# A change to a kernel

A Trainium2 kernel in raw Bass. Each change is traced through the code before it is run; then its result is given, and at the end why.

## The inputs

From the reference program:

~~~python
D_MODEL = 1024
BATCH = 1
SEQ = 512
DEPTH = 1
D_MIX = D_MODEL
D_CONF = D_MIX // 4
D_ATT = D_MIX // 4
D_SC = D_MIX // 4
D_POOL = D_MIX - D_CONF - D_ATT - D_SC
HEAD_DIM = 64
N_ATT_HEADS = D_ATT // HEAD_DIM
CONF_KERNEL = 31
SC_KERNEL = 3
POOL_WINDOWS = (2, 4, 8, 16)
N_POOL_GROUPS = len(POOL_WINDOWS)
POOL_GROUP_DIM = D_POOL // N_POOL_GROUPS
D_FF = 4 * D_MODEL
D_PLE = 256
Q_BLOCK = 128
EPS = 1e-6
SPLITS = (2 * D_CONF, D_ATT, D_ATT, D_ATT, N_ATT_HEADS, D_SC, D_SC, D_SC, D_POOL)
D_IN = sum(SPLITS)
SPLIT_IDX = tuple(int(s) for s in np.cumsum(SPLITS)[:-1])
HQ_A = 8
HKV_A = 2
DH_A = 64
WINDOW = 128
BLOCK_A = 128
H_B = 4
DK_B = 128
DV_B = 256
GK_RANK = 16
GATE_NORMALIZER = 16.0
CHUNK_B = 64
SUB_B = 16
D_FF_2 = 2816
CONV_W = 3
QA_W = HQ_A * DH_A
KVA_W = HKV_A * DH_A
QKB_W = H_B * DK_B
VB_W = H_B * DV_B
SPLITS_2 = (QA_W, KVA_W, KVA_W, QKB_W, QKB_W, VB_W, VB_W, GK_RANK, D_MODEL, D_MODEL)
_drawn_inputs = setup_inputs
def setup_inputs(seed=0):
    out = dict(first_inputs(seed))
    for name, value in second_inputs(seed + 1).items():
        if name != "x":
            out[name + "_2"] = value
    return out
def setup_inputs(seed=0):
    import zlib
    import numpy as np
    out = dict(_drawn_inputs(seed))
    spreads = {}
    factors = {'b_forget': 8.0,
     'conf_ln_g': 3.285,
     'conf_ln_b': 8.0,
     'pool_scale': 2.877,
     'g_ple_pre': 5.432,
     'ln_mix_g_2': 3.074,
     'q_norm_g_2': 8.0,
     'k_norm_g_2': 8.0,
     'sinks_2': 200.0,
     'b_gk_2': 7.726,
     'gla_norm_g_2': 7.176,
     'ln_ffn_g_2': 2.71,
     'conv_b_2': 8.0}
    for name, (base, spread) in spreads.items():
        noise = np.random.default_rng([zlib.crc32(name.encode()), seed]).standard_normal(out[name].shape)
        drawn = base * np.exp(spread * noise) if base else spread * noise
        out[name] = jnp.asarray(drawn.astype(out[name].dtype))
    for name, factor in factors.items():
        out[name] = (out[name] * factor).astype(out[name].dtype)
    return out
~~~

## The kernel

This version passes the check below. Parts that the changes do not touch are left out, as marked.

~~~python
import concourse.bass as bass
from concourse import mybir
from contextlib import ExitStack
import numpy as np
F32 = mybir.dt.float32
F32R = mybir.dt.float32r
I32 = mybir.dt.int32
U32 = mybir.dt.uint32
ACT = mybir.ActivationFunctionType
ALU = mybir.AluOpType
AX = mybir.AxisListType
T = 512
EPS = 1e-6
NEG = -1e30
CH = 8
NRAW = 3
NW = 4
AHEAD = 3
NBLK = 1864
STOP = 0
TAPGAP = 3
POOLED = (0, 1, 2, 3, 4, 5, 6, 7)
ATTGAP = 4
WING = 4
LVA = 6
LVB = 3
CONST_COLS = {}
PARAM_COLS = {}
def _layout(table, spec):
    at = 0
    for name, n in spec:
        table[name] = (at, at + n)
        at += n
    return at
N_CONST = _layout(CONST_COLS, [("ident", 128), ("causal", 512), ("band", 256), ("reset", 512),
                               ("level", 7 * 64), ("warm", 32), ("inv", 2), ("half", 2), ("one", 1)])
N_PARAM = _layout(PARAM_COLS, [("g_mix_pre", 8), ("g_mix_post", 8), ("g_mlp_pre", 8), ("g_mlp_post", 8),
# ... lines 38 to 44 left out
    def put(name, a):
        lo, hi = CONST_COLS[name]
        c[:, lo:hi] = a
# ... lines 48 to 70 left out
class Queue:
    ENGINES = ("pe", "act", "dve", "pool", "sp")
    def __init__(self):
        self.q = {e: [] for e in self.ENGINES}
        self.n = {e: 0 for e in self.ENGINES}
        self.dmas = {}
    def op(self, e, fn, waits, mark=True):
        flat = []
        def walk(w):
            if w is None:
                return
            if isinstance(w, list):
                for x in w:
                    walk(x)
            else:
                flat.append(w)
# ... lines 87 to 93 left out
    def dma(self, fn, sem, waits):
        self.dmas[sem] = self.dmas.get(sem, 0) + 16
        self.op("sp", fn, waits, mark=False)
        flat, f, _ = self.q["sp"][-1]
        self.q["sp"][-1] = (flat, f, (sem, 16))
        return (sem, self.dmas[sem])
    def play(self, e, eng, sems):
        seen = {}
        for waits, fn, inc in self.q[e]:
            for s, v in waits:
                if seen.get(s, 0) < v:
                    eng.wait_ge(sems[s], v)
                    seen[s] = v
            ins = fn(eng)
            if inc:
                ins.then_inc(sems[inc[0]], inc[1])
def block(name, r0, c0, nr=128, nc=128):
    return ((0, 0, name, r0, nr, c0, nc),)
class Net:
    def __init__(self, nc, dram, psum):
        self.nc = nc
        self.dram = dram
        self.k = Queue()
        self.bank = psum[:4]
        self.misc = psum[4:]
        self.gfree = [[] for _ in range(4)]
        self.mfree = [[] for _ in range(4)]
        self.turn = 0
        self.plan = []
        self.rel = {}
        self.conv = {}
        self.loaded = {}
        self.sides = []
        self.inside = False
        self.onpool = ()
        self.nrcol = 0
        self.gprev = None
        self.top = 1152
        f = self.fixed
        self.H = f("H", [128, 8, T])
        self.AH = f("AH", [128, 8, T], F32R)
        self.AL = f("AL", [128, 8, T], F32R)
        self.WR = f("WR", [128, NRAW, CH * 128])
        self.WH = f("WH", [128, NW, CH * 128], F32R)
        self.WL = f("WL", [128, NW, CH * 128], F32R)
        self.C = f("C", [128, N_CONST])
        self.PM = f("PM", [128, N_PARAM])
        self.GKU = f("GKU", [16, 512])
        self.NR = f("NR", [128, 448])
        self.base = self.top
    def fixed(self, name, shape, dt=F32):
        n = int(np.prod(shape[1:])) * 4
        t = self.nc.alloc_sbuf_tensor_at(name, shape, dt, offset=self.top)
        self.top += (n + 31) // 32 * 32
        return t
    def at(self, name, kb, shape, dt=F32):
        return self.nc.alloc_sbuf_tensor_at(name, shape, dt, offset=self.base + int(kb * 1024))
    def V(self, fn, *w):
        return self.k.op("dve", fn, w)
    def A(self, fn, *w):
        return self.k.op("act", fn, w)
    def G(self, fn, *w):
        self.gprev = self.k.op("pool", fn, w + (self.gprev,))
        return self.gprev
    def mm(self, out, l, r, start, stop, *w, mark=False, skip=False):
        return self.k.op("pe", lambda e: e.matmul(out, l, r, start=start, stop=stop, skip_group_check=skip), w, mark)
    def c(self, name):
        a, b = CONST_COLS[name]
        return self.C[:, a:b]
    def p(self, name, i=0, n=1, rows=128):
        a = PARAM_COLS[name][0] + i
        return self.PM[0:rows, a:a + n]
    def tt(self, eng, out, a, b, op, *w):
        return eng(lambda e: e.tensor_tensor(out, a, b, op), *w)
    def stt(self, out, a, s, b, op0, op1, *w):
        return self.V(lambda e: e.scalar_tensor_tensor(out, a, s, b, op0, op1), *w)
    def ts(self, out, a, s1, s2, op0, op1, *w):
        if s2 is None:
            return self.V(lambda e: e.tensor_scalar(out, a, s1, None, op0), *w)
        return self.V(lambda e: e.tensor_scalar(out, a, s1, s2, op0, op1), *w)
    def act(self, out, a, func, *w, scale=1.0, bias=0.0, acc=None):
        if acc is not None:
            return self.A(lambda e: e.activation(out, a, func, bias=bias, scale=scale, accum_out=acc), *w)
        return self.A(lambda e: e.activation(out, a, func, bias=bias, scale=scale), *w)
    def galloc(self):
        i = next(j % 4 for j in range(self.turn, self.turn + 4) if self.gfree[j % 4] is not None)
        self.turn = (i + 1) % 4
        w = self.gfree[i]
        self.gfree[i] = None
        return i, self.bank[i], w
    def gdone(self, i, *t):
        self.gfree[i] = list(t)
    def malloc(self, i):
        w = self.mfree[i]
        return self.misc[i], w
    def mdone(self, i, *t):
        self.mfree[i] = list(t)
    def load(self, c):
        if c * CH >= NBLK:
            return
        sl = c % NRAW
        out = self.WR[:, sl, :]
        self.loaded[c] = self.k.dma(lambda e: e.dma_start(out, self.dram["ws"][c]), f"w{sl}", [self.conv.get(c - NRAW)])
    def convert(self, c):
        if c * CH >= NBLK:
            return
        raw, hi, lo = self.WR[:, c % NRAW, :], self.WH[:, c % NW, :], self.WL[:, c % NW, :]
        t1 = self.act(hi, raw, ACT.Copy, self.loaded[c], self.rel.get(c - NW))
        t2 = self.tt(self.G if c % 8 in self.onpool else self.V, lo, raw, hi.bitcast(F32), ALU.subtract, t1, self.rel.get(c - NW))
        self.conv[c] = [t1, t2]
        self.load(c + NRAW)
    def weight(self, spec, n=1):
        i = len(self.plan)
        if i % CH == 0:
            self.convert(i // CH + AHEAD)
        self.plan.extend(spec if n > 1 else [spec])
        c, o = i // CH, (i % CH) * 128
        assert o + 128 * n <= CH * 128
        last = (i + n) % CH == 0
        a, b = o, o + 128 * n
        return (self.WH[:, c % NW, a:b], self.WL[:, c % NW, a:b], self.conv[c],
                c if last else None)
    def product(self, P, w, x, first, last, waits, mark, M=None):
        wh, wl, wt, c = w
        xh, xl, xt = x
        if M is not None:
            wh, wl = wh[:, M[0]:M[1]], wl[:, M[0]:M[1]]
        self.mm(P, wh, xh, first, False, wt, xt, waits)
        self.mm(P, wh, xl, False, False)
        t = self.mm(P, wl, xh, False, last, mark=mark or c is not None)
        if c is not None:
            self.rel[c] = t
        self.tick()
        return t
    def tile(self, specs, acts, M=128):
        i, P, w = self.galloc()
        n = len(specs)
        for j in range(n):
            t = self.product(P[0:M, :], self.weight(specs[j]), acts[j], j == 0, j == n - 1, w if j == 0 else [],
                             j == n - 1, None if M == 128 else (0, M))
        return i, P, t
    def group(self, specs, acts, hook=None):
        got = [self.galloc() for _ in specs]
        n = len(acts)
        full = [None] * len(specs)
        for j in range(n):
            for m in range(len(specs)):
                full[m] = self.product(got[m][1][:], self.weight(specs[m][j]), acts[j], j == 0, j == n - 1,
                                       got[m][2] if j == 0 else [], j == n - 1)
            if hook:
                hook(j)
        return [(got[m][0], got[m][1], full[m]) for m in range(len(specs))]
    def tokens(self, name, c0, nb, acts):
        got = [self.galloc() for _ in range(2)]
        full = [None] * 4
        W = 128 * nb
        for kt in range(8):
# ... lines 251 to 253 left out
            for n in range(4):
                P = got[n // 2][1][:, 256 * (n % 2):256 * (n % 2) + W]
# ... lines 256 to 258 left out
                full[n] = self.mm(P, xh[:, s], wl, False, kt == 7, mark=kt == 7 or (c is not None and n == 3), skip=True)
            if c is not None:
                self.rel[c] = full[3]
            for _ in range(nb):
                self.tick()
        return [(got[n // 2][0], got[n // 2][1][:, 256 * (n % 2):256 * (n % 2) + W], full[n // 2 * 2 + 1]) for n in range(4)]
    def rsqrt(self, ps, n, scale, *w):
        a = self.nrcol
        self.nrcol += 3 * n
        assert self.nrcol <= 424
        v, y, u = (self.NR[:, a + i * n:a + (i + 1) * n] for i in range(3))
        tv = self.ts(v, ps, scale, EPS, ALU.mult, ALU.add, *w)
        t = self.ts(u.bitcast(I32), v.bitcast(I32), 1, None, ALU.logical_shift_right, None, tv)
        t = self.ts(y.bitcast(I32), u.bitcast(I32), -1.0, float(0x5F3759DF), ALU.mult, ALU.add, t)
        for _ in range(3):
            t = self.stt(u, y, -0.5, y, ALU.mult, ALU.mult, t)
            t = self.tt(self.V, u, u, v, ALU.mult, t)
            t = self.stt(y, u, 1.5, y, ALU.add, ALU.mult, t)
        return y, t, tv
    def spread(self, P, r, *w):
        for n in range(4):
            t = self.mm(P[:, 128 * n:128 * n + 128], r[:, n:n + 1].broadcast_to([128, 128]), self.c("ident"),
                        True, True, *(w if n == 0 else ()), mark=n == 3)
        return t
    def squares(self, SQ):
        net = self
        class S:
            def __init__(s):
                s.P, s.w = net.malloc(0)
                s.n = 0
                s.queue = []
                s.slot = [[], []]
            def add(s, src, *w):
                i = s.n % 2
                s.n += 1
                sq = SQ[:, i, :]
                s.queue.append((s.n - 1, sq, i, None))
                t = net.act(sq, src, ACT.Square, *w, s.slot[i])
                s.queue[-1] = (s.n - 1, sq, i, t)
                return t
            def flush(s, last=False):
                for m, sq, i, t in s.queue:
                    for n in range(4):
                        s.t = net.mm(s.P[:, n:n + 1], sq[:, 128 * n:128 * n + 128], net.c("one"), m == 0 and n == 0,
                                     n == 3 and last, s.w if m == 0 else [], t, mark=n == 3, skip=True)
                    s.slot[i] = [s.t]
                s.queue = []
        return S()
    def beside(self, g):
        self.sides.append([g, 1])
    def tick(self):
        if self.inside:
            return
        for s in list(self.sides):
            s[1] -= 1
            if s[1] <= 0:
                self.piece(s)
    def piece(self, s):
        self.inside = True
        n = next(s[0], None)
        self.inside = False
        if n is None:
            self.sides.remove(s)
        else:
            s[1] = n
    def finish(self, until=None):
        while self.sides and not (until and until()):
            for s in list(self.sides):
                self.piece(s)
    def split(self, P, t, hi, lo, scale=None):
        t1 = self.act(hi, P, ACT.Copy, t, scale=1.0 if scale is None else scale)
        if scale is None:
            return self.tt(self.V, lo, P, hi.bitcast(F32), ALU.subtract, t1)
        return self.stt(lo, P, scale, hi.bitcast(F32), ALU.mult, ALU.subtract, t1)
    def head(self, g, ready, SQ, specs, RBC):
        sq = self.squares(SQ)
        acts = []
        def make(m):
            hi, h = self.AH[:, m, :], self.H[:, m, :]
            t = ready(m)
            return t, self.act(hi, h, ACT.Copy, t, scale=self.p(g, m))
        def rest(m, t, t1):
            hi, lo, h = self.AH[:, m, :], self.AL[:, m, :], self.H[:, m, :]
            t2 = self.stt(lo, h, self.p(g, m), hi.bitcast(F32), ALU.mult, ALU.subtract, t1)
            sq.add(h, t)
            acts.append((hi, lo, [t1, t2]))
        ahead = [make(0), make(1)]
        rest(0, *ahead[0])
        rest(1, *ahead[1])
        ahead = make(2)
        got = [self.galloc() for _ in range(3)]
        full = [None] * 3
        for j in range(8):
            for m in range(3):
                full[m] = self.product(got[m][1][:], self.weight(specs[m][j]), acts[j], j == 0, j == 7,
                                       got[m][2] if j == 0 else [], j == 7)
            sq.flush(last=False)
            if j < 6:
                nxt = make(j + 3) if j < 5 else None
                rest(j + 2, *ahead)
                ahead = nxt
        sq.flush(last=True)
        r, tr, tv = self.rsqrt(sq.P[:, 0:4], 4, 1.0 / 1024, sq.t)
        self.mdone(0, tv)
        out = [(got[m][0], got[m][1], full[m]) for m in range(3)]
        out.append(self.tile(specs[3], acts))
        B, w = self.malloc(1)
        tb = self.spread(B, r, tr, w)
        t = self.act(RBC[:], B[:], ACT.Copy, tb)
        self.mdone(1, t)
        return acts, r, tr, t, out
    def post(self, g, Y, yt, sq, TR, fill=()):
        fill = list(fill) + [lambda: None] * 2
        sq.flush(last=True)
        r, tr, tv = self.rsqrt(sq.P[:, 0:4], 4, 1.0 / 1024, sq.t)
        self.mdone(0, tv)
        fill[0]()
        B, w = self.malloc(1)
        tb = self.spread(B, r, tr, w)
        fill[1]()
        free = [[], []]
        def ready(m):
            u, h = TR[:, m % 2, :], self.H[:, m, :]
            t = self.stt(u, Y[:, m, :], self.p(g, m), B[:], ALU.mult, ALU.mult, tb, yt[m], free[m % 2])
            t2 = self.tt(self.G if m % 2 else self.V, h, h, u, ALU.add, t)
            free[m % 2] = [t2]
            if m == 7:
                self.mdone(1, t)
            return t2
        return ready
    def emit(self):
        d, k = self.dram, self.k
# ... lines 391 to 411 left out
        ready = self.mixer1(lambda m: [tx[m // 2], tp])
# ... lines 413 to 422 left out
    def mixer1(self, ready):
        at = self.at
        RBC = at("RBC1", 0, [128, T])
        BH = at("BH", 2, [128, 8, T], F32R)
        BL = at("BL", 18, [128, 8, T], F32R)
        UP = at("UP", 34, [128, 2, 30 + T])
        ACC = at("ACC", 38.5, [128, 2, T])
        SG = at("SG", 42.5, [128, 2, T])
        QA = at("QAUG", 46.5, [66, 4, T])
        KA = at("KAUG", 54.5, [66, 4, T])
        V4 = at("V4", 62.5, [128, 4, 256])
        SB = at("SB1", 66.5, [128, 2, T])
        PB = at("PB1", 70.5, [128, 2, T])
        PT = at("PT1", 74.5, [128, 2, T])
        FX = at("FX", 66.5, [4, 5, T])
        SC = at("SC", 78.5, [128, 3, T])
        SU = at("SU", 84.5, [128, 2 + T])
        PV = at("PV", 86.75, [128, 16 + T])
        S2 = at("S2", 89, [128, 16 + T])
        S4 = at("S4", 91.25, [128, 16 + T])
        DD = at("DD", 114.5, [128, 2, T])
        DH = at("DH", 94.5, [128, 2, T], F32R)
        DL = at("DL", 98.5, [128, 2, T], F32R)
        CHh = at("CHh", 102.5, [128, 2, T], F32R)
        CLl = at("CLl", 106.5, [128, 2, T], F32R)
        SQ = at("SQ1", 110.5, [128, 2, T])
        ST = at("ST1", 38.25, [128, 64])
        Y = at("Y1", 78.5, [128, 8, T])
        TR = at("TR1", 66.5, [128, 2, T])
        name = "w_in"
# ... lines 453 to 456 left out
        z3 = self.G(lambda e: e.memset(PV[:, 0:16], 0.0))
        z4 = self.G(lambda e: e.memset(QA[64:66, :, :], 1.0))
        z5 = self.G(lambda e: e.memset(KA[64:66, :, :], 1.0))
        z6 = self.G(lambda e: e.memset(FX[:, 4, :], 0.0))
        tiles = [fm(512), fm(640), fm(768), fm(896)]
        acts, r, tr, trb, out = self.head("g_mix_pre", ready, SQ, tiles, RBC)
        qk = []
        for q, (D, j) in enumerate(((QA, 0), (QA, 1), (KA, 0), (KA, 1))):
            i, P, t = out[q]
            for g in range(2):
                ps, rb, o = P[64 * g:64 * g + 64, :], RBC[64 * g:64 * g + 64, :], D[0:64, 2 * j + g, :]
                if q < 2:
                    t3 = self.stt(o, ps, 0.125, rb, ALU.mult, ALU.mult, t, trb)
                else:
                    t3 = self.tt(self.V, o, ps, rb, ALU.mult, t, trb)
                qk.append(t3)
            self.gdone(i, t3)
        vt = []
        for n, (i, P, t) in enumerate(self.tokens(name, 1024, 2, acts)):
            t = self.act(V4[:, n, :], P, ACT.Copy, t, tr, scale=r[:, n:n + 1])
            self.gdone(i, t)
            vt.append(t)
        self.onpool = POOLED
        spec = tuple((0, 4 * j, name, 128 * j, 128, 1280, 4) for j in range(8))
        i, P, w = self.galloc()
# ... lines 482 to 503 left out
        for j in range(2):
            i, P, t = self.tile(fm(256 + 128 * j), acts)
# ... lines 506 to 510 left out
        for j in range(2):
            i, P, t = self.tile(fm(128 * j), acts)
# ... lines 513 to 515 left out
        def conformer():
# ... lines 517 to 558 left out
            for m in range(2):
                i, P, t = self.tile([block("w_conf_pw", 128 * j, 128 * m) for j in range(2)], cs)
# ... lines 561 to 564 left out
        def attention():
# ... lines 566 to 568 left out
            U = len(units)
            for u in range(U + 2):
                if u < U:
                    h, n = units[u]
                    ab = u % 2
                    W = 128 * (n + 1)
# ... lines 575 to 603 left out
                if 1 <= u <= U:
# ... lines 605 to 612 left out
                    W = 128 * (n + 1)
# ... lines 614 to 620 left out
        for j in range(2):
            i, P, t = self.tile(fm(1284 + 768 + 128 * j), acts)
# ... lines 623 to 635 left out
            D = DD[:, j, :]
# ... lines 637 to 648 left out
        def pooled():
            for j in range(2):
                spec = ((0, 0, "w_pool", 128 * j, 64, 0, 64), (64, 64, "w_pool", 128 * j + 64, 64, 0, 64))
                i, P, t = self.tile([spec], [dd[j]])
                bt[6 + j] = self.split(P[:], t, BH[:, 6 + j, :], BL[:, 6 + j, :], scale=self.p("pool_scale", j))
                self.gdone(i, bt[6 + j])
        free = []
        for j in range(2):
            i, P, t = self.tile(fm(1284 + 512 + 128 * j), acts)
# ... lines 658 to 660 left out
            i, P, t = self.tile(fm(1284 + 128 * j), acts)
# ... lines 662 to 665 left out
            for q in (1, 2):
                t1 = self.stt(a, SU[:, q:q + T], self.p("w_sc", 3 * j + q), a, ALU.mult, ALU.add, t1)
            t1 = self.tt(self.G, a, a, RBC[:], ALU.mult, t1)
            i, P, t = self.tile(fm(1284 + 256 + 128 * j), acts)
            y = SC[:, 2, :]
# ... lines 671 to 680 left out
        def part(order, first):
            mix = [(BH[:, q, :], BL[:, q, :], bt[q]) for q in order]
            for m in range(8):
                i, P, t = self.tile([block("w_out", 128 * q, 128 * m) for q in order], mix)
                if first:
                    Yt[m] = self.act(Y[:, m, :], P[:], ACT.Copy, t)
                else:
                    Yt[m] = self.tt(self.V, Y[:, m, :], Y[:, m, :], P[:], ALU.add, t, Yt[m])
                self.gdone(i, Yt[m])
                if not first:
                    sq.flush()
                    sq.add(Y[:, m, :], Yt[m])
        part([6, 7, 4, 5], True)
        self.finish()
        self.onpool = ()
        sq = self.squares(SQ)
        part([2, 3, 0, 1], False)
        self.mixed = bt
        return self.post("g_mix_post", Y, Yt, sq, TR)
    def mlp1(self, ready):
        at = self.at
        RBC = at("RBC2", 0, [128, T])
        R2 = at("R2", 2, [128, T])
        FH = at("FH", 4, [128, 16, T], F32R)
        FL = at("FL", 36, [128, 16, T], F32R)
        Y = at("Y2", 68, [128, 8, T])
        TB = at("TB", 84, [128, 2, T])
        UB = at("UB", 88, [128, 2, T])
        PH = at("PH", 92, [128, 2, T], F32R)
        PL = at("PL", 96, [128, 2, T], F32R)
        PR = at("PR", 100, [128, 2, T])
        SQ = at("SQ2", 104, [128, 2, T])
        TR = at("TR2", 108, [128, 2, T])
        PJ = at("PJ", 4, [128, 8, T])
        tpl = self.k.dma(lambda e: e.dma_start(PR[:], self.dram["pT"]), "pl", [self.mixed])
        fu = lambda f: [block("w_up", 128 * j, 128 * f) for j in range(8)]
        acts, r, tr, trb, out = self.head("g_mlp_pre", ready, SQ, [fu(f) for f in range(4)], RBC)
        tr2 = self.tt(self.G, R2[:], RBC[:], RBC[:], ALU.mult, trb)
        th = self.act(PH[:], PR[:], ACT.Copy, tpl)
        tl = self.tt(self.V, PL[:], PR[:], PH[:].bitcast(F32), ALU.subtract, th)
        ple = [(PH[:, j, :], PL[:, j, :], [th, tl]) for j in range(2)]
        ft = [None] * 32
        fread = {}
        slot = [[], []]
        def up(f, i, P, t):
            s = f % 2
            tb, ub = TB[:, s, :], UB[:, s, :]
            t = self.act(tb, P[:], ACT.Relu, t, slot[s])
            self.gdone(i, t)
            t = self.tt(self.G, ub, tb, tb, ALU.mult, t, slot[s])
            hi, lo = FH[:, f % 16, :], FL[:, f % 16, :]
            t1 = self.act(hi, ub, ACT.Copy, t, fread.get(f - 16))
            t2 = self.tt(self.V, lo, ub, hi.bitcast(F32), ALU.subtract, t1)
            slot[s] = [t2]
            ft[f] = (hi, lo, [t1, t2])
        for f in range(4):
            up(f, *out[f])
        for f in range(4, 8):
            up(f, *self.tile(fu(f), acts))
        sq = None
        yt = [None] * 8
        def down(g):
            for m in range(8):
                i, P, t = self.tile([block("w_down", 128 * f, 128 * m) for f in range(8 * g, 8 * g + 8)], ft[8 * g:8 * g + 8])
                for f in range(8 * g, 8 * g + 8):
                    fread[f] = t
                y = Y[:, m, :]
                if g == 0:
                    yt[m] = self.V(lambda e, y=y, P=P: e.tensor_copy(y, P[:]), t)
                else:
                    yt[m] = self.tt(self.V, y, y, P[:], ALU.add, t, yt[m])
                self.gdone(i, yt[m])
                if g == 3:
                    yt[m] = self.tt(self.V, y, y, R2[:], ALU.mult, yt[m], tr2)
                    sq.flush()
                    sq.add(y, yt[m])
        for g in range(1, 4):
            for f in range(8 * g, 8 * g + 8):
                up(f, *self.tile(fu(f), acts))
            down(g - 1)
        sq = self.squares(SQ)
        down(3)
        pj = [None] * 8
        def proj(ms):
            for m in ms:
                i, P, t = self.tile([block("w_ple_proj", 128 * j, 128 * m) for j in range(2)], ple)
                pj[m] = self.act(PJ[:, m, :], P[:], ACT.Copy, t)
                self.gdone(i, pj[m])
        proj(range(0, 4))
        ready = self.post("g_mlp_post", Y, yt, sq, TR, [lambda: proj(range(4, 6)), lambda: proj(range(6, 8))])
        fg = lambda m: [block("w_ple_gate", 128 * j, 128 * m) for j in range(8)]
        acts, r, tr, trb, out = self.head("g_ple_pre", ready, SQ, [fg(m) for m in range(4)], RBC)
        sq = self.squares(SQ)
        yt = []
        slot = [[], []]
        def gate(m, i, P, t):
            tb, y = TB[:, m % 2, :], Y[:, m, :]
            t = self.tt(self.V, tb, P[:], RBC[:], ALU.mult, t, trb, slot[m % 2])
            self.gdone(i, t)
            t = self.act(tb, tb, ACT.Sigmoid, t)
            t = self.tt(self.V, y, PJ[:, m, :], tb, ALU.mult, t, pj[m])
            slot[m % 2] = [t]
            yt.append(t)
            sq.flush()
            sq.add(y, t)
        for m in range(4):
            gate(m, *out[m])
        for m in range(4, 8):
            gate(m, *self.tile(fg(m), acts))
        return self.post("g_ple_post", Y, yt, sq, TR)
    def mixer2(self, ready):
        at = self.at
        RBC = at("RBC3", 0, [128, T])
        G1 = at("G1", 2, [128, 8, T])
        BC = at("BC", 18, [128, 4, T])
        VB = at("VB", 26, [128, 4, 1024])
        AT = at("AT", 42, [128, 4, T])
        KT = at("KT", 50, [128, 4, T])
        EX = at("EX", 58, [128, 4, T])
        ST = at("ST2", 66, [128, 3, 1024])
        PT = at("PT2", 78, [128, 2, T])
        YA = at("YA2", 82, [128, 4, T])
        YAL = at("YAL", 82, [128, 4, T], F32R)
        RS = at("RS", 90, [128, 8, T])
        QA = at("QA2", 98, [128, 4, T])
        KA = at("KA2", 106, [128, T])
        VA = at("VA2", 108, [128, 4, 128])
        SB = at("SB2", 110, [128, 2, T])
        YAH = at("YAH", 106, [128, 4, T], F32R)
        SQ = at("SQ3", 114, [128, 2, T])
        YBH = at("YBH", 18, [128, 8, T], F32R)
        YBL = at("YBL", 34, [128, 8, T], F32R)
        MG = at("MG", 50, [128, 8, T])
        MGH = at("MGH", 50, [128, 8, T], F32R)
        MGL = at("MGL", 90, [128, 8, T], F32R)
        GA = at("GA", 78, [128, 2, T])
        GB = at("GB", 66, [128, 4, T])
        NS = self.NR
        name = "w_in_2"
# ... lines 820 to 825 left out
        fm = lambda c0: [block(name, 128 * j, c0) for j in range(8)]
        fq = lambda j: [((0, 0, name, 128 * q, 128, cols["qa"] + 64 * j, 64),
                         (0, 64, name, 128 * q, 128, cols["qa"] + 64 * (j + 4), 64)) for q in range(8)]
        acts, r, tr, trb, out = self.head("ln_mix", ready, SQ, [fq(j) for j in range(4)], RBC)
        QB = [G1[:, h, :] for h in range(4)]
        KB = [G1[:, 4 + h, :] for h in range(4)]
        tqa, tqb, tkb = [], [], []
        def evac(o, i, P, t):
            t = self.tt(self.V, o, P[:], RBC[:], ALU.mult, t, trb)
            self.gdone(i, t)
            return t
        for j in range(4):
            tqa.append(evac(QA[:, j, :], *out[j]))
        spec = tuple((0, 16 * j, name, 128 * j, 128, cols["gk"], 16) for j in range(8))
        i, P, w = self.galloc()
        wh, wl, wt, c = self.weight(spec)
        for j in range(8):
            xh, xl, xt = acts[j]
            s = slice(16 * j, 16 * j + 16)
            self.mm(P[0:16, :], wh[:, s], xh, j == 0, False, wt, xt, w if j == 0 else [])
            self.mm(P[0:16, :], wh[:, s], xl, False, False)
            t = self.mm(P[0:16, :], wl[:, s], xh, False, j == 7, mark=j == 7)
        if c is not None:
            self.rel[c] = t
        GL = PT[0:16, 0, :]
        tgl = self.tt(self.V, GL, P[0:16, :], RBC[0:16, :], ALU.mult, t, trb)
        self.gdone(i, tgl)
        tqa.append(evac(KA[:], *self.tile(fm(cols["ka"]), acts)))
        tg = []
        for hh in range(4):
# ... lines 856 to 861 left out
        for n, (i, P, t) in enumerate(self.tokens(name, cols["va"], 1, acts)):
# ... lines 863 to 868 left out
        def decay():
            t = self.stt(ex, bc, -1.0, bc, ALU.mult, ALU.min, tg)
            t = self.act(ex, ex, ACT.Exp, t)
            t = self.act(ex, ex, ACT.Ln, t, bias=1.0)
            t = self.stt(bc, bc, 0.0, ex, ALU.min, ALU.subtract, t)
            for hh in range(4):
                tb.append(self.V(lambda e, hh=hh: e.tensor_tensor_scan(BC[:, hh, :], self.c("reset"), BC[:, hh, :], 0.0,
                                                                      ALU.mult, ALU.add), t))
# ... lines 877 to 879 left out
        def window():
# ... lines 881 to 909 left out
            NSK = NS[:, 424:432]
            tns = self.ts(NSK, self.p("sinks", 0, 8), -1.0, None, ALU.mult, None)
            units = [(j, n) for j in range(4) for n in range(4)]
            U = len(units)
# ... lines 914 to 916 left out
            for u in range(U + 2):
                if u < U:
# ... lines 919 to 921 left out
                    W = 128 * nk
# ... lines 923 to 984 left out
        def levels():
            QT = ST[:, 0, :]
# ... lines 987 to 994 left out
            def weights(h, tex):
                n = 2048 // (2 * h)
                B = v(bc, h)
                ref = B[:, :, 0, h - 1:h].broadcast_to([128, n, h])
                t1 = self.tt(self.V, half(ex[:, 0:1024], h), B[:, :, 1, :], ref, ALU.subtract, tb, tex)
                t2 = self.tt(self.G, half(ex[:, 1024:2048], h), ref, B[:, :, 0, :], ALU.subtract, tb, tex)
                return self.act(ex, ex, ACT.Exp, t1, t2, scale=1.0 / 16)
# ... lines 1002 to 1049 left out
            DC = self.NR[:, 432:448]
# ... lines 1051 to 1083 left out
            for hh in range(4):
                for eh in range(2):
                    i, P, w = self.galloc()
                    for n in range(4):
                        s = slice(128 * n, 128 * n + 128)
                        e0 = 256 * hh + 128 * eh
                        t = self.mm(P[:, s], VB[:, n, e0:e0 + 128], AT[:, hh, s], True, n == 0, w, self.tat, vbt, mark=True)
                        if n:
                            t = self.mm(P[:, s], ST[:, n - 1, e0:e0 + 128], KT[:, hh, s], False, True, tst, tqe, mark=True)
                    t = self.act(G1[:, 2 * hh + eh, :], P[:], ACT.Copy, t, tkd, tqe)
                    self.gdone(i, t)
                    self.yb.append(t)
                yield 2
            self.finish(lambda: len(self.ya) == 4)
            M2, w = self.malloc(2)
            sf = [[], []]
            for hh in range(4):
                tq_ = []
                for eh in range(2):
                    tq_.append(self.act(SQ[:, eh, :], G1[:, 2 * hh + eh, :], ACT.Square, self.yb[2 * hh + eh], sf[eh]))
                yield 3
                for eh in range(2):
                    for n in range(4):
                        o = 4 * hh + n
                        t = self.mm(M2[:, o:o + 1], SQ[:, eh, 128 * n:128 * n + 128], self.c("one"),
                                    hh == 0 and eh == 0 and n == 0, eh == 1, tq_[eh], w, mark=True, skip=True)
                    sf[eh] = [t]
            ry, try_, tv = self.rsqrt(M2[:, 0:16], 16, 1.0 / 256, t)
            self.mdone(2, tv)
            yield 6
            for hh in range(4):
                B, w = self.malloc(hh % 2)
                tb_ = self.spread(B, ry[:, 4 * hh:4 * hh + 4], try_, w)
                for eh in range(2):
                    m = 2 * hh + eh
                    y = G1[:, m, :]
                    t = self.stt(y, y, self.p("gla_g", eh), B[:], ALU.mult, ALU.mult, tb_, sf)
                    t2 = self.tt(self.G, y, y, RS[:, m, :], ALU.mult, t, trs[m])
                    t3 = self.act(YBH[:, m, :], y, ACT.Copy, t2)
# ... lines 1123 to 1131 left out
        for h in range(4):
            tkb.append(evac(KB[h], *self.tile(fm(cols["kb"] + 128 * h), acts)))
            if h == 1:
                decay()
        for h in range(4):
            i, P, t = self.tile(fm(cols["qb"] + 128 * h), acts)
# ... lines 1138 to 1147 left out
        for m in range(8):
            if m == 4:
                self.finish(lambda: len(self.ya) == 4)
            i, P, t = self.tile(fm(cols["rb"] + 128 * m), acts)
# ... lines 1152 to 1159 left out
        def gate(m, nm, g, *w):
            i, P, t = self.tile(fm(cols[nm] + 128 * m), acts)
            t = self.tt(self.V, g, P[:], RBC[:], ALU.mult, t, trb, *w)
            self.gdone(i, t)
            return self.act(g, g, ACT.Sigmoid, t)
        mga = [None] * 8
        gf = [self.ya] * 2
        for m in range(8):
# ... lines 1168 to 1171 left out
            i, P, t = self.tile(specs, yas)
# ... lines 1173 to 1183 left out
        for m in range(8):
            s = m % 4
            i, P, t = self.tile([block("w_branch_b_2", 128 * q, 128 * m) for q in range(8)], self.ybs)
# ... lines 1187 to 1198 left out
        for m in range(8):
            i, P, t = self.tile([block("w_out_2", 128 * q, 128 * m) for q in range(8)], mg)
# ... lines 1201 to 1205 left out
    def mlp2(self, ready):
        at = self.at
        RBC = at("RBC4", 0, [128, T])
        FH = at("FH2", 2, [128, 16, T], F32R)
        FL = at("FL2", 34, [128, 16, T], F32R)
        Y = at("Y4", 66, [128, 8, T])
        AP = at("AP4", 82, [128, 4, 2 + T])
        SS = at("SS4", 90.25, [128, 4, T])
        GG = at("GG4", 98.25, [128, 2, T])
        OT = at("OT4", 102.25, [128, 2, T])
        SQ = at("SQ4", 114, [128, 2, T])
        name = "w_ffn_in_2"
        fa = lambda f: [block(name, 128 * j, 128 * f) for j in range(8)]
        fu = lambda f: [block(name, 128 * j, 2816 + 128 * f) for j in range(8)]
        z = [self.G(lambda e, s=s: e.memset(AP[:, s, 0:2], 0.0), self.mixed) for s in range(4)]
        acts, r, tr, trb, out = self.head("ln_ffn", ready, SQ, [fa(0), fa(1), fu(0), fu(1)], RBC)
        st = [None] * 22
        apf = [[] for _ in range(4)]
        ssf = [[] for _ in range(4)]
# ... lines 1225 to 1227 left out
        def first(f, i, P, t):
            s = f % 4
            a, c = AP[:, s, :], SS[:, s, :]
            t = self.tt(self.V, a[:, 2:2 + T], P[:], RBC[:], ALU.mult, t, trb, apf[s], z[s])
            self.gdone(i, t)
            t = self.act(c, a[:, 2:2 + T], ACT.Identity, t, ssf[s], scale=self.p("conv_w", 3 * f + 2), bias=self.p("conv_b", f))
            for q in (1, 0):
                t = self.stt(c, a[:, q:q + T], self.p("conv_w", 3 * f + q), c, ALU.mult, ALU.add, t)
            apf[s] = [t]
            st[f] = self.act(c, c, ACT.Silu, t)
        def second(f, i, P, t):
            s, g = f % 4, GG[:, f % 2, :]
            t = self.tt(self.V, g, P[:], SS[:, s, :], ALU.mult, t, st[f], ggf[f % 2])
            self.gdone(i, t)
            ssf[s] = [t]
            hi, lo = FH[:, f % 16, :], FL[:, f % 16, :]
            t1 = self.act(hi, g, ACT.Copy, t, fread.get(f - 16))
            t2 = self.tt(self.V, lo, g, hi.bitcast(F32), ALU.subtract, t1)
            ggf[f % 2] = [t2]
            ft[f] = (hi, lo, [t1, t2])
# ... lines 1248 to 1253 left out
        def pairs(fs):
            for f in fs:
                first(f, *self.tile(fa(f), acts))
                second(f, *self.tile(fu(f), acts))
        def down(fs, n):
            for m in range(8):
                i, P, t = self.tile([block("w_ffn_out_2", 128 * f, 128 * m) for f in fs], [ft[f] for f in fs])
                for f in fs:
                    fread[f] = t
                y = Y[:, m, :]
                if n == 0:
                    yt[m] = self.V(lambda e, y=y, P=P: e.tensor_copy(y, P[:]), t)
                else:
                    yt[m] = self.tt(self.V, y, y, P[:], ALU.add, t, yt[m])
                self.gdone(i, yt[m])
                if n == 2:
                    t = self.tt(self.V, y, y, RBC[:], ALU.mult, yt[m])
                    t = self.tt(self.V, y, y, self.H[:, m, :], ALU.add, t)
                    self.k.dma(lambda e, m=m, y=y: e.dma_start(self.dram["out"][:, m, :], y), f"o{m % 4}", [t])
# ... lines 1273 to 1279 left out
def build(nc, dram):
    with ExitStack() as ctx:
        psum = [ctx.enter_context(nc.psum_tensor(f"P{i}", [128, T], F32)) for i in range(8)]
        net = Net(nc, dram, psum)
# ... lines 1284 to 1286 left out
        sems = {n: ctx.enter_context(nc.semaphore("s_" + n)) for n in names}
        blk = ctx.enter_context(nc.Block())
        @blk.sync
        def _(e):
            k.play("sp", e, sems)
        @blk.tensor
        def _(e):
            k.play("pe", e, sems)
        @blk.scalar
        def _(e):
            k.play("act", e, sems)
        @blk.vector
        def _(e):
            k.play("dve", e, sems)
        @blk.gpsimd
        def _(e):
            k.play("pool", e, sems)
    return net.plan
def kernel(**inputs):
# ... lines 1306 to 1310 left out
    def din(name, shape):
        return nc.dram_tensor("in_" + name, shape, F32, kind="ExternalInput").ap()
    dram = {"xT": din("xT", (128, 8, T)), "pT": din("pT", (128, 2, T)), "params": din("params", (128, N_PARAM)),
            "gku": din("gku", (16, 512)), "const": din("const", (128, N_CONST)),
            "ws": din("ws", (nch, 128, CH * 128)),
            "out": nc.dram_tensor("out", (128, 8, T), F32, kind="ExternalOutput").ap()}
# ... lines 1317 to 1324 left out
    for i, spec in enumerate(plan):
        c, o = i // CH, (i % CH) * 128
        for dp, dc, n, r0, nr, c0, ncol in spec:
            ws[c, dp:dp + nr, o + dc:o + dc + ncol] = w[n][r0:r0 + nr, c0:c0 + ncol]
    def tiles(v):
        return v.reshape(-1, 128).T
    pm = np.zeros((128, N_PARAM), np.float32)
    def put(name, v):
        lo, hi = PARAM_COLS[name]
        pm[0:v.shape[0], lo:hi] = v
    for name, src in (("g_mix_pre", "g_mix_pre"), ("g_mix_post", "g_mix_post"), ("g_mlp_pre", "g_mlp_pre"),
                      ("g_mlp_post", "g_mlp_post"), ("g_ple_pre", "g_ple_pre"), ("g_ple_post", "g_ple_post"),
                      ("ln_mix", "ln_mix_g_2"), ("ln_ffn", "ln_ffn_g_2"), ("conf_g", "conf_ln_g"),
                      ("conf_b", "conf_ln_b"), ("pool_scale", "pool_scale"), ("b_gk", "b_gk_2"),
                      ("gla_g", "gla_norm_g_2"), ("conv_b", "conv_b_2")):
# ... lines 1340 to 1344 left out
    put("qg", np.tile(a["q_norm_g_2"][0], 2).reshape(128, 1))
    put("kg", np.tile(a["k_norm_g_2"][0], 2).reshape(128, 1))
    put("sinks", np.broadcast_to(a["sinks_2"][0].reshape(2, 4).T.reshape(1, 8), (128, 8)))
    def feat(x, n):
        return np.ascontiguousarray(x.T.reshape(n, 128, T).transpose(1, 0, 2))
# ... lines 1350 to 1355 left out
~~~

## The check

Each version is built for the chip and then run in the instruction-level simulator with its race detector on. The run must end, and the outputs must be finite and agree with the reference within bounds. A version can fail by a data race, a semaphore race, a deadlock, NaN or inf, wrong values, a read of memory that it has not written, or a refusal by the build. The simulator fills memory that was never written with NaN and refuses most reads of bytes that still belong to an earlier tile.

## Change 1, to the kernel above

~~~diff
--- before.py
+++ after.py
@@ -280,29 +280,30 @@
             t = self.mm(P[:, 128 * n:128 * n + 128], r[:, n:n + 1].broadcast_to([128, 128]), self.c("ident"),
                         True, True, *(w if n == 0 else ()), mark=n == 3)
         return t
-    def squares(self, SQ):
+    def squares(self, SQ, AC):
         net = self
         class S:
             def __init__(s):
                 s.P, s.w = net.malloc(0)
                 s.n = 0
-                s.queue = []
                 s.slot = [[], []]
             def add(s, src, *w):
                 i = s.n % 2
+                if s.n == 0:
+                    s.acc = net.act(AC, src, ACT.Square, *w)
+                else:
+                    t = net.act(SQ[:, i, :], src, ACT.Square, *w, s.slot[i])
+                    if s.n < 7:
+                        s.acc = net.tt(net.G, AC, AC, SQ[:, i, :], ALU.add, t, s.acc)
+                        s.slot[i] = [s.acc]
+                    else:
+                        s.last = t
                 s.n += 1
-                sq = SQ[:, i, :]
-                s.queue.append((s.n - 1, sq, i, None))
-                t = net.act(sq, src, ACT.Square, *w, s.slot[i])
-                s.queue[-1] = (s.n - 1, sq, i, t)
-                return t
-            def flush(s, last=False):
-                for m, sq, i, t in s.queue:
+            def sums(s):
+                for x, t in ((AC, s.acc), (SQ[:, 1, :], s.last)):
                     for n in range(4):
-                        s.t = net.mm(s.P[:, n:n + 1], sq[:, 128 * n:128 * n + 128], net.c("one"), m == 0 and n == 0,
-                                     n == 3 and last, s.w if m == 0 else [], t, mark=n == 3, skip=True)
-                    s.slot[i] = [s.t]
-                s.queue = []
+                        s.t = net.mm(s.P[:, n:n + 1], x[:, 128 * n:128 * n + 128], net.c("one"), x is AC and n == 0,
+                                     x is not AC, s.w, t, mark=n == 3, skip=True)
         return S()
     def beside(self, g):
         self.sides.append([g, 1])
@@ -330,8 +331,8 @@
         if scale is None:
             return self.tt(self.V, lo, P, hi.bitcast(F32), ALU.subtract, t1)
         return self.stt(lo, P, scale, hi.bitcast(F32), ALU.mult, ALU.subtract, t1)
-    def head(self, g, ready, SQ, specs, RBC):
-        sq = self.squares(SQ)
+    def head(self, g, ready, SQ, AC, specs, RBC):
+        sq = self.squares(SQ, AC)
         acts = []
         def make(m):
             hi, h = self.AH[:, m, :], self.H[:, m, :]
@@ -352,12 +353,11 @@
             for m in range(3):
                 full[m] = self.product(got[m][1][:], self.weight(specs[m][j]), acts[j], j == 0, j == 7,
                                        got[m][2] if j == 0 else [], j == 7)
-            sq.flush(last=False)
             if j < 6:
                 nxt = make(j + 3) if j < 5 else None
                 rest(j + 2, *ahead)
                 ahead = nxt
-        sq.flush(last=True)
+        sq.sums()
         r, tr, tv = self.rsqrt(sq.P[:, 0:4], 4, 1.0 / 1024, sq.t)
         self.mdone(0, tv)
         out = [(got[m][0], got[m][1], full[m]) for m in range(3)]
@@ -369,7 +369,7 @@
         return acts, r, tr, t, out
     def post(self, g, Y, yt, sq, TR, fill=()):
         fill = list(fill) + [lambda: None] * 2
-        sq.flush(last=True)
+        sq.sums()
         r, tr, tv = self.rsqrt(sq.P[:, 0:4], 4, 1.0 / 1024, sq.t)
         self.mdone(0, tv)
         fill[0]()
@@ -446,6 +446,7 @@
         CHh = at("CHh", 102.5, [128, 2, T], F32R)
         CLl = at("CLl", 106.5, [128, 2, T], F32R)
         SQ = at("SQ1", 110.5, [128, 2, T])
+        AC = DD[:, 0, :]
         ST = at("ST1", 38.25, [128, 64])
         Y = at("Y1", 78.5, [128, 8, T])
         TR = at("TR1", 66.5, [128, 2, T])
@@ -459,7 +460,7 @@
         z5 = self.G(lambda e: e.memset(KA[64:66, :, :], 1.0))
         z6 = self.G(lambda e: e.memset(FX[:, 4, :], 0.0))
         tiles = [fm(512), fm(640), fm(768), fm(896)]
-        acts, r, tr, trb, out = self.head("g_mix_pre", ready, SQ, tiles, RBC)
+        acts, r, tr, trb, out = self.head("g_mix_pre", ready, SQ, AC, tiles, RBC)
         qk = []
         for q, (D, j) in enumerate(((QA, 0), (QA, 1), (KA, 0), (KA, 1))):
             i, P, t = out[q]
@@ -688,12 +689,11 @@
                     Yt[m] = self.tt(self.V, Y[:, m, :], Y[:, m, :], P[:], ALU.add, t, Yt[m])
                 self.gdone(i, Yt[m])
                 if not first:
-                    sq.flush()
                     sq.add(Y[:, m, :], Yt[m])
         part([6, 7, 4, 5], True)
         self.finish()
         self.onpool = ()
-        sq = self.squares(SQ)
+        sq = self.squares(SQ, AC)
         part([2, 3, 0, 1], False)
         self.mixed = bt
         return self.post("g_mix_post", Y, Yt, sq, TR)
@@ -710,11 +710,12 @@
         PL = at("PL", 96, [128, 2, T], F32R)
         PR = at("PR", 100, [128, 2, T])
         SQ = at("SQ2", 104, [128, 2, T])
+        AC = at("AC2", 112, [128, T])[:]
         TR = at("TR2", 108, [128, 2, T])
         PJ = at("PJ", 4, [128, 8, T])
         tpl = self.k.dma(lambda e: e.dma_start(PR[:], self.dram["pT"]), "pl", [self.mixed])
         fu = lambda f: [block("w_up", 128 * j, 128 * f) for j in range(8)]
-        acts, r, tr, trb, out = self.head("g_mlp_pre", ready, SQ, [fu(f) for f in range(4)], RBC)
+        acts, r, tr, trb, out = self.head("g_mlp_pre", ready, SQ, AC, [fu(f) for f in range(4)], RBC)
         tr2 = self.tt(self.G, R2[:], RBC[:], RBC[:], ALU.mult, trb)
         th = self.act(PH[:], PR[:], ACT.Copy, tpl)
         tl = self.tt(self.V, PL[:], PR[:], PH[:].bitcast(F32), ALU.subtract, th)
@@ -752,13 +753,12 @@
                 self.gdone(i, yt[m])
                 if g == 3:
                     yt[m] = self.tt(self.V, y, y, R2[:], ALU.mult, yt[m], tr2)
-                    sq.flush()
                     sq.add(y, yt[m])
         for g in range(1, 4):
             for f in range(8 * g, 8 * g + 8):
                 up(f, *self.tile(fu(f), acts))
             down(g - 1)
-        sq = self.squares(SQ)
+        sq = self.squares(SQ, AC)
         down(3)
         pj = [None] * 8
         def proj(ms):
@@ -769,8 +769,8 @@
         proj(range(0, 4))
         ready = self.post("g_mlp_post", Y, yt, sq, TR, [lambda: proj(range(4, 6)), lambda: proj(range(6, 8))])
         fg = lambda m: [block("w_ple_gate", 128 * j, 128 * m) for j in range(8)]
-        acts, r, tr, trb, out = self.head("g_ple_pre", ready, SQ, [fg(m) for m in range(4)], RBC)
-        sq = self.squares(SQ)
+        acts, r, tr, trb, out = self.head("g_ple_pre", ready, SQ, AC, [fg(m) for m in range(4)], RBC)
+        sq = self.squares(SQ, AC)
         yt = []
         slot = [[], []]
         def gate(m, i, P, t):
@@ -781,7 +781,6 @@
             t = self.tt(self.V, y, PJ[:, m, :], tb, ALU.mult, t, pj[m])
             slot[m % 2] = [t]
             yt.append(t)
-            sq.flush()
             sq.add(y, t)
         for m in range(4):
             gate(m, *out[m])
@@ -813,6 +812,7 @@
         MG = at("MG", 50, [128, 8, T])
         MGH = at("MGH", 50, [128, 8, T], F32R)
         MGL = at("MGL", 90, [128, 8, T], F32R)
+        AC = PT[:, 0, :]
         GA = at("GA", 78, [128, 2, T])
         GB = at("GB", 66, [128, 4, T])
         NS = self.NR
@@ -826,7 +826,7 @@
         fm = lambda c0: [block(name, 128 * j, c0) for j in range(8)]
         fq = lambda j: [((0, 0, name, 128 * q, 128, cols["qa"] + 64 * j, 64),
                          (0, 64, name, 128 * q, 128, cols["qa"] + 64 * (j + 4), 64)) for q in range(8)]
-        acts, r, tr, trb, out = self.head("ln_mix", ready, SQ, [fq(j) for j in range(4)], RBC)
+        acts, r, tr, trb, out = self.head("ln_mix", ready, SQ, AC, [fq(j) for j in range(4)], RBC)
         QB = [G1[:, h, :] for h in range(4)]
         KB = [G1[:, 4 + h, :] for h in range(4)]
         tqa, tqb, tkb = [], [], []
@@ -1101,13 +1101,12 @@
                 tq_ = []
                 for eh in range(2):
                     tq_.append(self.act(SQ[:, eh, :], G1[:, 2 * hh + eh, :], ACT.Square, self.yb[2 * hh + eh], sf[eh]))
+                ta = self.tt(self.G, SQ[:, 0, :], SQ[:, 0, :], SQ[:, 1, :], ALU.add, tq_)
                 yield 3
-                for eh in range(2):
-                    for n in range(4):
-                        o = 4 * hh + n
-                        t = self.mm(M2[:, o:o + 1], SQ[:, eh, 128 * n:128 * n + 128], self.c("one"),
-                                    hh == 0 and eh == 0 and n == 0, eh == 1, tq_[eh], w, mark=True, skip=True)
-                    sf[eh] = [t]
+                for n in range(4):
+                    o = 4 * hh + n
+                    t = self.mm(M2[:, o:o + 1], SQ[:, 0, 128 * n:128 * n + 128], self.c("one"), True, True, ta, w, mark=True)
+                sf = [[t], [t]]
             ry, try_, tv = self.rsqrt(M2[:, 0:16], 16, 1.0 / 256, t)
             self.mdone(2, tv)
             yield 6
@@ -1213,12 +1212,13 @@
         SS = at("SS4", 90.25, [128, 4, T])
         GG = at("GG4", 98.25, [128, 2, T])
         OT = at("OT4", 102.25, [128, 2, T])
+        AC = at("AC4", 106.25, [128, T])[:]
         SQ = at("SQ4", 114, [128, 2, T])
         name = "w_ffn_in_2"
         fa = lambda f: [block(name, 128 * j, 128 * f) for j in range(8)]
         fu = lambda f: [block(name, 128 * j, 2816 + 128 * f) for j in range(8)]
         z = [self.G(lambda e, s=s: e.memset(AP[:, s, 0:2], 0.0), self.mixed) for s in range(4)]
-        acts, r, tr, trb, out = self.head("ln_ffn", ready, SQ, [fa(0), fa(1), fu(0), fu(1)], RBC)
+        acts, r, tr, trb, out = self.head("ln_ffn", ready, SQ, AC, [fa(0), fa(1), fu(0), fu(1)], RBC)
         st = [None] * 22
         apf = [[] for _ in range(4)]
         ssf = [[] for _ in range(4)]
~~~

### Trace

1. The diff, hunk by hunk.
   - `squares`: the queue and `flush` go. `add` puts square 0 in `AC`, squares 1 to 7 in SQ slots, and Pool adds squares 1 to 6 into `AC`. `sums` issues eight matmuls into misc bank 0.
   - `head` and `post`: `flush` becomes `sums`, and `head` takes `AC`.
   - mixer1: `AC = DD[:, 0, :]`, at 114.5 to 116.5 KiB, used by the head and by the second `squares`.
   - mlp1: `AC2` at 112 to 114, used by four calls.
   - mixer2: `AC = PT[:, 0, :]`, at 78 to 80, head only.
   - GLA norm: Pool adds the two squares in SQ slot 0, then four single-shot matmuls into `M2`.
   - mlp2: `AC4` at 106.25 to 108.25, head only.

2. Counts inside `add`. n=0: ScalarE writes `AC`. n=1: slot 1, Pool `AC += SQ1`, `s.slot[1] = [s.acc]`. n=2: slot 0. n=3: slot 1, whose ScalarE write waits for the n=1 add. n=6: slot 0. n=7: i=1, the write waits for the n=5 add, no Pool add, `s.last = t`. `sums` reads `AC` after `s.acc` (n=6) and `SQ[:, 1, :]` after `s.last`. All eight squares are counted once. Pool operands are all SBUF, which is legal.

3. Does the PSUM grouping still add up? `x is AC and n == 0` gives start only to the first matmul, on column 0. The Trainium skill's PSUM page says start clears the bits of the whole bank for the quadrants written, so columns 1 to 3 overwrite, and the second four add. Each column ends with AC plus the last square. `s.w` is waited on first, and `s.t` is the marked eighth matmul. This closes.

4. mixer1 head. Who else holds 114.5 to 116.5 then? `DD` only; SQ1 ends at 114.5. The first write waits on `ready(0)`. The actual `DD` writes lie in partly left-out lines, so their waits cannot be read; by program position they follow the head. The second use starts after `self.finish()` and after `part([6, 7, 4, 5], True)`, with square 0 waiting on `Yt[0]` of the second part. Y1 covers 78.5 to 94.5 and TR1 66.5 to 70.5, both clear of `AC`. Nothing visible conflicts.

5. mlp1. `AC2` at 112 to 114 overlaps SQ1 (110.5 to 114.5). Is SQ1 still read when `AC2` is first written? That write is `net.act(AC, src, ACT.Square, *w)` with w from mixer1's `post.ready(0)`. Its `stt` waits `tb`, the spread, issued on PE after `sums` and after rsqrt waited on `sq.t`. Pool's slot reads precede `sums` through `s.acc`. Ordered. Within mlp1, SQ2 is 104 to 108 and TR2 108 to 112, so neither overlaps `AC2`. Reuse by the next `squares` waits on a `yt[0]`, a `y` or, in the `g_ple_pre` head, a `ready(0)` that follows later PE work, so the earlier `sums` reads are behind it.

6. mixer2 head. The buffer is `PT = at("PT2", 78, [128, 2, T])`, slot 0 at 78 to 80. Which earlier reads are still pending there? mlp1 has `Y = at("Y2", 68, [128, 8, T])`: tile m lies at 68 + 2m. Tile 5 lies at 78 to 80, exactly `AC`. mlp1 ends with `return self.post("g_ple_post", Y, yt, sq, TR)`, and `ready` reads `Y[:, m, :]` only when called. The hand-over in `emit` is partly left out. The printed `mixer2(self, ready)` passes its argument to `head`, and `g_ple_post` is the norm just before this block, so its `ready` is the natural argument.

7. Run that head by hand.
   - Before the loop: `make(0)`, `make(1)` call `ready(0)`, `ready(1)`, reading Y tiles 0 and 1. `rest(0)` runs `sq.add`: ScalarE writes 78 to 80 with the square of H tile 0. `rest(1)` adds Pool's n=1 add into 78 to 80. Then `make(2)`.
   - j=0: `make(3)` (Pool residual add, m=3), then `rest(2)` with Pool's n=2 add.
   - j=1: `make(4)` (VectorE residual add), then `rest(3)` with Pool's n=3 add.
   - j=2: `make(5)`: `self.stt(u, Y[:, m, :], ...)` with m=5 reads 78 to 80.
   Thus the bytes of Y tile 5 are overwritten by `AC` in the recorded order before their use.

8. Is that read at least ordered against the Pool adds? Its waits are `tb, yt[m], free[m % 2]`, with `free[1]` being Pool's residual add of m=3. Through the `gprev` chain that add follows the n=1 add, so ScalarE's write and the n=1 add are ordered before the read. Pool's n=2 and n=3 adds come after the m=3 residual add on Pool. Does VectorE learn of them elsewhere? `make(4)` waits `free[0]`, a VectorE op. `rest(3)` waits ScalarE's hi copy of tile 3, issued before square 2; square 3 itself waits only for Pool's residual add of m=3 and the n=1 add. `yt[5]` and `tb` predate the head. No wait covers the n=2 add. VectorE's read of 78 to 80 and Pool's write of the same bytes are unordered: a data race.

9. The values are damaged too: `ready(5)` multiplies partial sums of squares instead of the gated Y tile 5, so H tile 5 goes wrong. That holds even if the n=2 add happens to come late, since the n=1 add is certainly in.

10. After the head, `GL = PT[0:16, 0, :]` is written with `trb` waited on. `trb` follows the spread, which follows `sums` on PE, so this reuse is closed.

11. GLA norm. `ta` waits both squares. The four matmuls wait `ta`; each has start and stop, and the clearing touches bits, not earlier columns' data. `sf = [[t], [t]]` makes the next squares wait for PE, which follows Pool's read of slot 1. This closes.

12. mlp2. `AC4` at 106.25 to 108.25 starts where OT4 ends (106.25) and is below SQ4 (114). It overlaps mixer2's `YAH` (106 to 114), read by PE in the branch-a tiles, long before the `w_out_2` tiles that complete H. Nothing visible is pending.

13. Weighing. The arithmetic of the new sums and the bank use hold. The fault is the placement of mixer2's `AC` over Y2 tile 5 while the lazy `ready` still has to read it. Both the unordered Pool write against the VectorE read and the clobbered values follow on that path. The race detector meets the unordered pair during the run, before outputs are compared. The expected failure is a data race, with wrong values as second. The remaining doubt is the left-out hand-over in `emit`.

Verdict before the run: it fails with a data race (chance of passing: 4 in 100).

### Result

The version read memory that it had not written, or went out of bounds.

~~~text
RuntimeError: Attempt to read data for sbuf tensor Y2_90 (id: 47) accessed memory that's potentially conflicting with
  - PT2_108 (line 150, 
~~~

## Trying a fix

Steps 6 and 7 found it. The message, cut after "line 150", shows a read of Y2_90 (id 47) conflicting with PT2_108, the tensor behind mixer2's `AC`. A repair needs bytes whose earlier readers have finished: `QA[:, 0, :]`, 98 to 100, qualifies, and its next write waits for `trb`.

~~~diff
--- before.py
+++ after.py
@@ -813,5 +813,5 @@
         MGH = at("MGH", 50, [128, 8, T], F32R)
         MGL = at("MGL", 90, [128, 8, T], F32R)
-        AC = PT[:, 0, :]
+        AC = QA[:, 0, :]
         GA = at("GA", 78, [128, 2, T])
         GB = at("GB", 66, [128, 4, T])
~~~

98 to 100 KiB lies above Y2 (68 to 84) and below TR2 (108 to 112). Its last holder, PL, was read by projection matmuls that precede the spread behind `ready(0)`. The next write, `evac(QA[:, 0, :], ...)`, waits for `trb`, hence for the `sums` reads. No space is added. Left-out lines, the later reuse of SQ slot 0 in the GLA norm and AC4 remain as risks that the early stop could have hidden; the printed waits cover them. Chance of passing: 90 in 100.

The patched version passed the check.

The build and the simulator run passed, so `AC` at 98 to 100 KiB conflicts with no pending read in the check; the patched version was not run on a chip. The patch cures the fault: it gives up nothing of the change and adds no wait, since `evac(QA[:, 0, :], ...)` already waited for `trb`. The forecast's "the printed waits cover them" is too strong: printed waits cannot vouch for left-out lines, though the run as a whole passed.

## Why change 1 failed

The message shows the rule at work: the simulator refuses most reads, under the old name, of bytes that another tensor's write has taken. A residual step counts as a read at the moment `ready(m)` is called, inside the next `head`.

Before the change no printed line wrote `PT` before or during that head. Its first printed write, `GL`, is a VectorE op recorded after all eight `ready` reads on the same engine, and it waits for `trb`.

By the code's order a chip would be harmed too, silently: `ready(5)` would multiply sums of squares into H tile 5 (not run).

The trace in hindsight. Steps 6, 7 and 9 reach the real cause. Step 13 went wrong in its ranking: "The race detector meets the unordered pair during the run, before outputs are compared." It weighed the race only against wrong values and never against the simulator's refusal of a read of bytes that hold another tensor's data. Step 8 had already shown that ScalarE's first write and Pool's n=1 add into `AC` are ordered before `ready(5)`. The misplaced read is thus certain on every schedule.

Step 8's race survives a recount: the n=2 add follows Pool's m=3 residual add, and the `stt` of `make(5)` waits on nothing later from Pool. It was not reported in the failing run. The patched version does not have it, because `AC` no longer shares bytes with Y2.

To carry over. When a scratch buffer is placed over an address range whose old contents later code, such as a deferred callback, still reads, list each such read against the first write under the new name. If that write is ordered first and the read is issued before the later unordered write, the simulator's refusal of a read from another tile's bytes comes ahead of a race with that later write.
